# A change to a kernel

A Trainium2 kernel in Tile for eight cores. Each change is traced through the code before it is run; then its result is given, and at the end why.

## The inputs

From the reference program:

~~~python
D_MODEL = 2048
BATCH = 1
SEQ = 256
DEPTH = 2
GRID_W = 64
POOL_WINDOWS = (2, 4, 8, 16)
POOL_GROUPS = 4
POOL_GROUP_W = D_MODEL // 16
POOL_W = POOL_GROUPS * POOL_GROUP_W
ATT_HEAD_DIM = 128
ATT_HEADS = (D_MODEL - POOL_W) // ATT_HEAD_DIM
ATT_KV_HEADS = 4
ATT_GROUP = ATT_HEADS // ATT_KV_HEADS
Q_W = ATT_HEADS * ATT_HEAD_DIM
KV_W = ATT_KV_HEADS * ATT_HEAD_DIM
Q_BLOCK = 128
ROPE_THETA = 10000.0
AB_IN_W = POOL_W + Q_W + 2 * KV_W
AB_OUT_W = POOL_W + Q_W
MLSTM_HEADS = 8
MLSTM_HEAD_DIM = D_MODEL // MLSTM_HEADS
MLSTM_W = MLSTM_HEADS * MLSTM_HEAD_DIM
MLSTM_CHUNK = 64
C_IN_W = 4 * MLSTM_W + 4 * MLSTM_HEADS
FORGET_BIAS = 3.0
D_FF = 5632
CONV_WIDTH = 3
NORM_EPS = 1e-6
kernel_name = "hybrid_pool_gqa_mlstm_convffn_encoder"
_drawn_inputs = setup_float32
def setup_float32(seed: int = 0) -> dict:
    key = jax.random.key(0)
    ks = jax.random.split(key, 20)
    n_even = (DEPTH + 1) // 2
    n_odd = DEPTH // 2
    f32 = jnp.float32
    def dense(k, shape, fan_in):
        return jax.random.normal(k, shape, f32) * (fan_in ** -0.5)
    def gain(k, shape):
        return 1.0 + 0.02 * jax.random.normal(k, shape, f32)
    x = jax.random.normal(ks[0], (BATCH, SEQ, D_MODEL), f32)
    norm_mix = gain(ks[1], (DEPTH, D_MODEL))
    norm_ffn = gain(ks[2], (DEPTH, D_MODEL))
    w_in_ab = dense(ks[3], (n_even, D_MODEL, AB_IN_W), D_MODEL)
    pool_w = dense(ks[4], (n_even, POOL_GROUPS, POOL_GROUP_W, POOL_GROUP_W), POOL_GROUP_W)
    pool_scale = gain(ks[5], (n_even, POOL_W))
    q_norm = gain(ks[6], (n_even, ATT_HEAD_DIM))
    k_norm = gain(ks[7], (n_even, ATT_HEAD_DIM))
    w_out_ab = dense(ks[8], (n_even, AB_OUT_W, D_MODEL), AB_OUT_W)
    w_in_c = dense(ks[9], (n_odd, D_MODEL, C_IN_W), D_MODEL)
    gate_base = jnp.array([0.0, FORGET_BIAS, 0.0, FORGET_BIAS], f32)[None, :, None]
    b_gate_c = (gate_base + 0.1 * jax.random.normal(ks[10], (n_odd, 4, MLSTM_HEADS), f32)).reshape(
        n_odd, 4 * MLSTM_HEADS
    )
    h_norm_c = gain(ks[11], (n_odd, MLSTM_W))
    w_out_c = dense(ks[12], (n_odd, MLSTM_W, D_MODEL), MLSTM_W)
    w_up = dense(ks[13], (DEPTH, D_MODEL, 2 * D_FF), D_MODEL)
    conv_w = dense(ks[14], (DEPTH, CONV_WIDTH, 2 * D_FF), CONV_WIDTH)
    conv_b = 0.02 * jax.random.normal(ks[15], (DEPTH, 2 * D_FF), f32)
    w_down = dense(ks[16], (DEPTH, D_FF, D_MODEL), D_FF)
    return {
        "x": x,
        "norm_mix": norm_mix,
        "norm_ffn": norm_ffn,
        "w_in_ab": w_in_ab,
        "pool_w": pool_w,
        "pool_scale": pool_scale,
        "q_norm": q_norm,
        "k_norm": k_norm,
        "w_out_ab": w_out_ab,
        "w_in_c": w_in_c,
        "b_gate_c": b_gate_c,
        "h_norm_c": h_norm_c,
        "w_out_c": w_out_c,
        "w_up": w_up,
        "conv_w": conv_w,
        "conv_b": conv_b,
        "w_down": w_down,
    }
def setup_float32(seed=0):
    import zlib
    import numpy as np
    out = dict(_drawn_inputs(seed))
    spreads = {}
    factors = {'pool_scale': 4.151,
     'q_norm': 8.0,
     'k_norm': 8.0,
     'h_norm_c': 23.05,
     'norm_ffn': 3.138,
     'conv_b': 3.208}
    for name, (base, spread) in spreads.items():
        noise = np.random.default_rng([zlib.crc32(name.encode()), seed]).standard_normal(out[name].shape)
        drawn = base * np.exp(spread * noise) if base else spread * noise
        out[name] = jnp.asarray(drawn.astype(out[name].dtype))
    for name, factor in factors.items():
        out[name] = (out[name] * factor).astype(out[name].dtype)
    return out
def setup_inputs():
    return {k: jnp.asarray(v).astype(jnp.bfloat16) for k, v in setup_float32(0).items()}
~~~

## The kernel

This version passes the check below.

~~~python
import numpy as np
import ml_dtypes
import concourse.bass as bass
import concourse.tile as tile
from concourse import mybir
BF = mybir.dt.bfloat16
F32 = mybir.dt.float32
AF = mybir.ActivationFunctionType
OP = mybir.AluOpType
AX = mybir.AxisListType
ALL = ("core_a", "core_b", "hbm")
GROUPS = [list(range(8))]
S = 256
D = 2048
FS = 704
EPS = 1e-6
BIG = 1e30
DOWN = (((0, 0, 127), (1, 0, 129)), ((0, 0, 127), (1, 0, 65), (1, 65, 64)))
NT = (127, 129)
PIECES = ((0, 1, 2), (10,), (3, 4))
CHUNKS = ((0,), (1, 2))
def input_shard_spec():
    return {
        "w_out_ab": (None, None, ALL),
        "w_out_c": (None, None, ALL),
        "w_down": (None, None, ALL),
    }
def _tables():
    half, quarter = 64, 32
    inv = (1.0 / (np.float32(10000.0) ** (np.arange(0, half, 2, dtype=np.float32) / np.float32(half)))).astype(np.float32)
    t = np.arange(S)
    row = (t // 64).astype(np.float32)
    col = (t % 64).astype(np.float32)
    ar, ac = row[:, None] * inv[None], col[:, None] * inv[None]
    ang = np.concatenate([ar, ar, ac, ac], -1).astype(np.float32)
    cos, sin = np.cos(ang), np.sin(ang)
    sgn = np.ones((1, 128), np.float32)
    sgn[:, 0:32] = -1
    sgn[:, 64:96] = -1
    sins = sin * sgn
    rope = np.stack([cos.reshape(2, 128, 128), sins.reshape(2, 128, 128)], 0)
    rope = rope.transpose(2, 0, 1, 3).reshape(128, 512)
    i = np.arange(128)
    low = (i[:, None] <= i[None]).astype(np.float32)
    common = np.concatenate(
        [
            low,
            low.T,
            (1 - low) * BIG,
            (1 - low.T) * BIG,
        ],
        1,
    ).astype(np.float32)
    percore = np.zeros((8, 128, 10), np.float32)
    eye = np.zeros((8, 128, 128), ml_dtypes.bfloat16)
    ag = np.zeros((8, 2, 128, 256), ml_dtypes.bfloat16)
    for r in range(8):
        percore[r, :, r] = 1
        b = r % 2
        percore[r, :, 8] = b
        percore[r, :, 9] = 1 - b
        eye[r] = np.eye(128) * (1 - b)
        if b:
            w = (2, 4, 8, 16)[r // 2]
            m = np.zeros((S, S), np.float64)
            for tt in range(S):
                lo, hi = max(tt - w // 2, 0), min(tt + w // 2, S)
                m[lo:hi, tt] += 1.0 / (hi - lo)
                m[tt, tt] -= 1.0
            ag[r] = m.reshape(2, 128, 256)
    return rope.astype(np.float32), common, percore, eye, ag
def kernel(tc, ins, outs):
    nc = tc.nc
    V, A, G, T = nc.vector, nc.scalar, nc.gpsimd, nc.tensor
    out = outs[0]
    rope_np, common_np, percore_np, eyep_np, ag_np = _tables()
    d_rope = nc.inline_tensor(rope_np, name="c_rope")
    d_common = nc.inline_tensor(common_np, name="c_common")
    d_percore = nc.inline_tensor(percore_np.reshape(8 * 128, 10), name="c_percore")
    d_eyep = nc.inline_tensor(eyep_np.reshape(8 * 128, 128), name="c_eyep")
    d_ag = nc.inline_tensor(ag_np.reshape(8 * 256, 256), name="c_ag")
    d_idb = nc.inline_tensor(np.eye(128, dtype=ml_dtypes.bfloat16), name="c_idb")
    d_idf = nc.inline_tensor(np.eye(128, dtype=np.float32), name="c_idf")
    spid = nc.sync.partition_id()
    from contextlib import ExitStack
    es = ExitStack()
    es.enter_context(tc.manual_schedule(engines={mybir.EngineType.PE, mybir.EngineType.Pool, mybir.EngineType.DVE, mybir.EngineType.Activation}))
    sb = es.enter_context(tc.sbuf_pool(name="sb", bufs=1))
    pp = es.enter_context(tc.psum_pool(name="pp", bufs=8))
    def st(shape, dt=F32, name=None, **k):
        return sb.tile(shape, dt, name=name, **k)
    b_gath = [st([128, 8, 2, 128], BF, f"gath{c}") for c in range(2)]
    b_xa = [[st([128, 8, 1, 128], BF, f"xa{c}{m}") for m in range(2)] for c in range(2)]
    b_xm = st([128, 8, 2, 256], BF, "xm")
    b_sa = [[st([128, 8], F32, f"sa{l}{c}") for c in range(2)] for l in range(2)]
    b_sam = st([128, 8, 2], F32, "sam")
    b_al = [
        [st([128, 4, NT[c]] if p_[0] == 10 else [128, 8, len(p_), NT[c]], BF, f"al{i}{c}") for i, p_ in enumerate(PIECES)]
        for c in range(2)
    ]
    cc = es.enter_context(
        tc.collective(
            replica_groups=GROUPS,
            shared_outs=[t[:] for t in (*b_gath, *b_xa[0], *b_xa[1], b_xm, *b_sa[0], *b_sa[1], b_sam, *b_al[0], *b_al[1])],
            sems=34,
        )
    )
    sems = iter(cc.sems)
    def send(dst, src, pat="R p a f -> S p R a f", **sizes):
        sem = next(sems)
        kw = dict(sizes=sizes) if sizes else {}
        inc = cc.remote_dma_broadcast_einops(dst, src, remote_sem=sem, repeat=pat, **kw)
        cc.wait_inc(sem, inc, acquire=[dst])
    es0 = ExitStack()
    s0 = es0.enter_context(tc.sbuf_pool(name="s0", bufs=1))
    def s0t(shape, dt=F32, name=None, tag=None):
        return s0.tile(shape, dt, name=name, **(dict(tag=tag) if tag else {}))
    def ps(shape, dt=F32, name="ps"):
        return pp.tile(shape, dt, name=name, tag="ps")
    stream, small, window = [], [], [3]
    gated = []
    def pump(n, after):
        for k in range(min(n, len(gated))):
            wload(*gated.pop(0), after=after if k == 0 else None)
    def wload(dst, src, after=None):
        ins_ = nc.sync.dma_start(out=dst, in_=src)
        inst = getattr(ins_, "ins", ins_)
        stream.append(inst)
        if len(stream) > 16 + window[0]:
            tc.add_manual_dep(
                inst,
                stream[-1 - window[0]].name,
                mybir.DependencyInfo(mybir.DependencyClass.Sync, mybir.DependencyReason.DATA),
                reason="stream window",
            )
        if after is not None:
            tc.add_manual_dep(
                inst,
                getattr(after, "ins", after).name,
                mybir.DependencyInfo(mybir.DependencyClass.Sync, mybir.DependencyReason.DATA),
                reason="exchange first",
            )
        for _ in range(min(2 if len(small) > 8 else 1, len(small))):
            o_, i_ = small.pop(0)
            sm = nc.sync.dma_start(out=o_, in_=i_)
            if len(stream) > 32:
                tc.add_manual_dep(
                    getattr(sm, "ins", sm),
                    stream[-1 - window[0]].name,
                    mybir.DependencyInfo(mybir.DependencyClass.Sync, mybir.DependencyReason.DATA),
                    reason="stream window",
                )
    onesb = st([128, 128], BF, "onesb")
    V.memset(onesb[:], 1.0)
    onesf = st([128, 128], F32, "onesf")
    V.memset(onesf[:], 1.0)
    mhalf = st([128, 8], F32, "mhalf")
    V.memset(mhalf[:], -0.5)
    def rsqrt(o, i, n):
        G.tensor_tensor(o, i, mhalf[:, 0:n], OP.pow)
    def warm(n):
        p = ps([128, 128], name="warm")
        for i in range(n):
            T.matmul(p[:], lhsT=onesb[:], rhs=onesb[:], start=i == 0, stop=i == n - 1)
    idb = st([128, 128], BF, "idb")
    idf = st([128, 128], F32, "idf")
    x_sb = [s0t([128, 2, 1024], BF, f"x_sb{h}", tag=f"x_sb{h}") for h in range(2)]
    stg0 = s0t([16, 128], BF, "stg0")
    A.dma_start(out=stg0[:], in_=ins["norm_mix"][0, :].rearrange("(k p) -> k p", p=128))
    A.dma_start(out=idb[:], in_=d_idb[:, :])
    def load_x(i):
        nc.sync.dma_start(
            out=x_sb[i // 2][:, :, 512 * (i % 2) : 512 * (i % 2) + 512],
            in_=ins["x"][0, :, 512 * i : 512 * i + 512].rearrange("(t p) d -> p t d", p=128),
        )
    load_x(0)
    j_s = spid // 2
    b_s = spid % 2
    wab = ins["w_in_ab"]
    c0 = 512 + j_s * 384 + b_s * 256
    c1 = (1 - b_s) * (512 + j_s * 384 + 128) + b_s * (j_s * 128)
    ck = 2048 + j_s * 128
    cv_ = 2560 + j_s * 128
    cols = [nc.sync.snap(c) for c in (ck, cv_, c0, c1)]
    def sload(dst, src):
        small.append((dst, src))
    rowv = st([1, 544], BF, "rowv")
    sload(rowv[:, 0:128], ins["q_norm"][0:1, :])
    sload(rowv[:, 128:256], ins["k_norm"][0:1, :])
    rope = s0t([128, 2, 2, 128], F32, "rope")
    sload(rope[:].rearrange("p a b c -> p (a b c)"), d_rope[:, :])
    sload(idf[:], d_idf[:, :])
    pc = st([128, 10], F32, "pc")
    sload(pc[:], d_percore[bass.ds(spid * 128, 128), :])
    agm = s0t([128, 2, 256], BF, "agm")
    sload(agm[:], d_ag[bass.ds(spid * 256, 256), :].rearrange("(a p) t -> p a t", p=128))
    eyep = s0t([128, 128], BF, "eyep")
    sload(eyep[:], d_eyep[bass.ds(spid * 128, 128), :])
    pw = s0t([128, 128], BF, "pw")
    sload(pw[:], ins["pool_w"][0, bass.ds(j_s, 1), :, :].rearrange("a c d -> (a c) d"))
    x_own = st([128, 2, 256], BF, "x_own")
    sload(x_own[:], ins["x"][0, :, bass.ds(spid * 256, 256)].rearrange("(a p) d -> p a d", p=128))
    stg1 = st([7, 128], BF, "stg1")
    stgc = [st([11, 4, 128], BF, f"stgc{l}") for l in range(2)]
    gpid = nc.gpsimd.partition_id()
    for l in (-1, 0, 1):
        src = ins["norm_mix"][1, bass.ds(gpid * 256, 256)] if l < 0 else ins["norm_ffn"][l, bass.ds(gpid * 256, 256)]
        G.dma_start(out=stg1[2 + 2 * l : 4 + 2 * l, :], in_=src.rearrange("(m p) -> m p", p=128))
    gj = nc.gpsimd.snap(gpid // 2 * 128)
    G.dma_start(out=stg1[6:7, :], in_=ins["pool_scale"][0:1, bass.ds(gj, 128)])
    w_ab = st([128, 16, 512], BF, "w_ab", tag="w16")
    hold, small[:] = list(small), []
    for n in range(16):
        kg, i = (n // 2) % 4, n % 2 + 2 * (n // 8)
        wload(
            w_ab[:, 4 * kg : 4 * kg + 4, 128 * i : 128 * i + 128],
            wab[0, 512 * kg : 512 * kg + 512, bass.ds(cols[i], 128)].rearrange("(k p) c -> p k c", p=128),
        )
        if n in (1, 3, 5):
            load_x(1 + n // 2)
        if n == 3:
            small.extend(hold[:2])
        if n == 8:
            small.extend(hold[2:4])
    gofs = nc.sync.snap(spid * FS)
    vofs = nc.sync.snap(spid * FS + 5632)
    def load_conv(l):
        gofs, vofs = nc.gpsimd.snap(gpid * FS), nc.gpsimd.snap(gpid * FS + 5632)
        def sload(o_, i_):
            G.dma_start(out=o_, in_=i_)
        for gv, o in enumerate((gofs, vofs)):
            t5, h = slice(5 * gv, 5 * gv + 5), slice(64 * gv, 64 * gv + 64)
            cw, cb = ins["conv_w"], ins["conv_b"]
            sload(stgc[l][t5, 0:3, :], cw[l, :, bass.ds(o, 640)].rearrange("j (t c) -> t j c", c=128))
            sload(stgc[l][10:11, 0:3, h], cw[l, :, bass.ds(o + 640, 64)].rearrange("j (t c) -> t j c", t=1))
            sload(stgc[l][t5, 3, :], cb[l, bass.ds(o, 640)].rearrange("(t c) -> t c", c=128))
            sload(stgc[l][10:11, 3, h], cb[l, bass.ds(o + 640, 64)].rearrange("(t c) -> t c", t=1))
    small.extend(hold[4:])
    sload(rowv[:, 256:288], ins["b_gate_c"][0:1, :])
    load_conv(0)
    load_conv(1)
    wo0 = st([128, 16, 256], BF, "wo0", tag="wo")
    for j in range(4):
        wload(
            wo0[:, 4 * j : 4 * j + 3, :],
            ins["w_out_ab"][0, 128 * (4 + 3 * j) : 128 * (7 + 3 * j), :].rearrange("(k p) c -> p k c", p=128),
        )
    wload(
        wo0[:].rearrange("p (j t) c -> p j t c", t=4)[:, :, 3, :],
        ins["w_out_ab"][0, 0:512, :].rearrange("(k p) c -> p k c", p=128),
    )
    def load_up(l, ch, free=99):
        a, n = ((0, 384), (384, 320))[ch]
        w = st([128, 16, 2, n], BF, f"wup{ch}", tag=f"wup{ch}")
        for kg in range(4):
            for o in (gofs, vofs):
                o_ = nc.sync.snap(o + a)
                ld = (
                    w[:, 4 * kg : 4 * kg + 4, int(o is vofs), :],
                    ins["w_up"][l, 512 * kg : 512 * kg + 512, bass.ds(o_, n)].rearrange("(k p) c -> p k c", p=128),
                )
                if free > 0:
                    wload(*ld)
                else:
                    gated.append(ld)
                free -= 1
        return w
    def load_down(l):
        w = st([128, 8, 5, 256], BF, "wdn", tag="wdn")
        wr = st([128, 4, 256], BF, "wdr", tag="wdr")
        rows = ins["w_down"][l, :, :].rearrange("(r q) c -> r q c", q=FS)
        for r in range(8):
            sload(wr[16 * r : 16 * r + 16, :, :], rows[r, 640:704, :].rearrange("(p a) c -> p a c", a=4))
        for r in range(8):
            wload(w[:, r, :, :], rows[r, 0:640, :].rearrange("(t p) c -> p t c", p=128))
        return w, wr
    window[0] = 4
    wup0 = [load_up(0, 0, 6), load_up(0, 1, 0)]
    A.preload_act_table_set("exp_and_others")
    warm(24)
    p = ps([128, 16], BF, name="g0")
    T.transpose(p[:], stg0[:], idb[0:16, 0:16])
    g0 = st([128, 16], F32, "g0")
    V.tensor_copy(g0[:], p[:])
    xh = s0t([128, 16, 256], BF, "xh")
    xl = s0t([128, 16, 256], BF, "xl")
    def x_T(dg):
        p = ps([128, 2, 256], BF, name="xT")
        for i in range(2):
            o = 128 * ((2 * dg + i) % 8)
            for tt in range(2):
                T.transpose(p[:, i, 128 * tt : 128 * tt + 128], x_sb[dg // 4][:, tt, o : o + 128], idb[:])
        for i in range(2):
            dt = 2 * dg + i
            A.activation(xh[:, dt, :], p[:, i, :], AF.Identity, scale=g0[:, dt : dt + 1])
        for i in range(2):
            dt = 2 * dg + i
            V.scalar_tensor_tensor(xl[:, dt, :], p[:, i, :], g0[:, dt : dt + 1], xh[:, dt, :], OP.mult, OP.subtract)
    ssx = s0t([128, 2, 2], F32, "ssx")
    junk = s0t([128, 1024], BF, "junk", tag="junk")
    msx = s0t([128, 2], F32, "msx")
    rx = s0t([128, 2], F32, "rx")
    msxe = s0t([128, 2], F32, "msxe")
    pkv = [ps([128, 256], name=f"kv{tt}") for tt in range(2)]
    pq = [ps([128, 256], name=f"q{tt}") for tt in range(2)]
    def inproj(k, tt, q):
        sl = slice(128 * tt, 128 * tt + 128)
        p, o, n = (pq[tt], 256, 256) if q else (pkv[tt], 0, 128)
        hi = dict(lhsT=xh[:, k, sl], rhs=w_ab[:, k, o : o + 256], skip_group_check=True)
        lo = dict(lhsT=xl[:, k, sl], rhs=w_ab[:, k, o : o + n], skip_group_check=True)
        if k < 15:
            T.matmul(p[:], start=k == 0, stop=False, **hi)
        T.matmul(p[:, 0:n], start=False, stop=False, **lo)
        if k == 15:
            T.matmul(p[:], start=False, stop=True, **hi)
    rowb = st([128, 256], F32, "rowb")
    prow = ps([128, 256], name="rowb")
    x_T(0)
    x_T(1)
    warm(8)
    for dg in range(8):
        if dg in (1, 3, 4, 5):
            x_T(dg + 2)
        if dg == 6:
            T.matmul(prow[:], lhsT=onesb[0:1, :], rhs=rowv[:, 0:256], start=True, stop=True)
            V.tensor_copy(rowb[:], prow[:])
        for k in (2 * dg, 2 * dg + 1):
            for tt in range(2):
                inproj(k, tt, 0)
        if dg in (0, 2):
            x_T(dg + 2)
    def x_squares(h):
        for tt in range(2):
            A.activation(junk[:], x_sb[h][:, tt, :], AF.Square, accum_out=ssx[:, h, tt : tt + 1])
    x_squares(0)
    cosg = s0t([128, 2, 3, 128], F32, "cosg")
    sing = s0t([128, 2, 3, 128], F32, "sing")
    sc = 128.0**-0.5
    def rope_tables(u):
        for tt in range(2):
            gr = rowb[:, 0:128] if u < 2 else rowb[:, 128:256]
            f = 1.0 if u < 2 else sc
            V.scalar_tensor_tensor(cosg[:, tt, u, :], rope[:, 0, tt, :], f, gr, OP.mult, OP.mult)
            for a in range(2):
                V.scalar_tensor_tensor(
                    sing[:, tt, u, :].rearrange("p (h a c) -> p h a c", h=2, a=2)[:, :, a, :],
                    rope[:, 1, tt, :].rearrange("p (h a c) -> p h a c", h=2, a=2)[:, :, a, :],
                    f,
                    gr.rearrange("p (h a c) -> p h a c", h=2, a=2)[:, :, 1 - a, :],
                    OP.mult,
                    OP.mult,
                )
    def x_stat():
        V.tensor_tensor(msx[:], ssx[:, 0, :], ssx[:, 1, :], OP.add)
        V.tensor_scalar(msx[:], msx[:], 1.0 / D, EPS, OP.mult, OP.add)
        rsqrt(rx[:], msx[:], 2)
        V.tensor_scalar(msxe[:], msx[:], EPS, None, OP.mult)
    qT = s0t([128, 2, 256], F32, "qT")
    kT = s0t([128, 256], F32, "kT")
    uv = s0t([128, 2, 2, 128], BF, "uv")
    rq = s0t([128, 2, 3], F32, "rq")
    jk = s0t([128, 128], BF, "jk")
    def vw(z):
        return z.rearrange("p (u a c) -> p u a c", a=2, c=32)
    class Rope:
        def __init__(self, tt, us, src):
            self.tt, self.u0, self.n, self.src = tt, us[0], len(us), src
            n = self.n
            self.ssq = s0t([128, n], F32, f"ssq{tt}{n}")
            self.t1 = s0t([128, n, 128], F32, f"t1{tt}{n}")
            self.t2 = s0t([128, n, 128], F32, f"t2{tt}{n}")
        def squares(self):
            for u in range(self.n):
                A.activation(jk[:], self.src[:, 128 * u : 128 * u + 128], AF.Square, accum_out=self.ssq[:, u : u + 1])
        def mul1(self):
            V.tensor_tensor(
                self.t1[:].rearrange("p u c -> p (u c)"), self.src[:, 0 : 128 * self.n],
                cosg[:, self.tt, self.u0 : self.u0 + self.n].rearrange("p u c -> p (u c)"), OP.mult,
            )
        def mul2(self):
            for a in range(2):
                V.tensor_tensor(
                    vw(self.t2[:].rearrange("p u c -> p (u c)"))[:, :, a, :],
                    vw(self.src[:, 0 : 128 * self.n])[:, :, 1 - a, :],
                    vw(sing[:, self.tt, self.u0 : self.u0 + self.n].rearrange("p u c -> p (u c)"))[:, :, a, :],
                    OP.mult,
                )
            V.tensor_tensor(self.t1[:], self.t1[:], self.t2[:], OP.add)
        def rms(self):
            V.tensor_scalar(self.ssq[:], self.ssq[:], 1.0 / 128, msxe[:, self.tt : self.tt + 1], OP.mult, OP.add)
            rsqrt(rq[:, self.tt, self.u0 : self.u0 + self.n], self.ssq[:], self.n)
    def k_T():
        rk = [Rope(tt, (2,), pkv[tt]) for tt in range(2)]
        for r in rk:
            r.squares()
        x_squares(1)
        for r in rk:
            r.mul1()
            r.mul2()
        rope_tables(0)
        x_stat()
        for r in rk:
            r.rms()
        for tt in range(2):
            A.activation(uv[:, tt, 1, :], pkv[tt][:, 128:256], AF.Identity, scale=rx[:, tt : tt + 1])
        rope_tables(1)
        for tt in range(2):
            V.tensor_scalar(rk[tt].t1[:, 0, :], rk[tt].t1[:, 0, :], rq[:, tt, 2:3], None, OP.mult)
        return [r.t1 for r in rk]
    pkT = [None]
    def kT_pe(t1k):
        pkT[0] = ps([128, 2, 128], name="kT")
        for tt in range(2):
            T.transpose(pkT[0][:, tt, :], t1k[tt][:, 0, :], idf[:])
    def kT_out():
        V.tensor_copy(kT[:], pkT[0][:].rearrange("p t c -> p (t c)"))
    def q_T(tt, t1):
        pt_ = []
        for u in (1, 0):
            pt_.append(ps([128, 128], name="qT"))
            T.transpose(pt_[-1][:], t1[:, u, :], idf[:])
        V.tensor_copy(qT[:, 1, 128 * tt : 128 * tt + 128], pt_[0][:])
        A.activation(qT[:, 0, 128 * tt : 128 * tt + 128], pt_[1][:], AF.Copy)
    psc = [None, None]
    def scores(tq):
        psc[tq] = [None, None]
        for h in (1, 0):
            p = psc[tq][h] = ps([128, 256], name="scores")
            T.matmul(p[:], lhsT=qT[:, h, 128 * tq : 128 * tq + 128], rhs=kT[:], start=True, stop=True)
    rope_tables(2)
    t1k = k_T()
    for k in range(8):
        for tt in range(2):
            inproj(k, tt, 1)
    for k in range(8, 16):
        inproj(k, 0, 1)
    kT_pe(t1k)
    for k in range(8, 13):
        inproj(k, 1, 1)
    rq0, rq1 = (Rope(tt, (0, 1), pq[tt]) for tt in range(2))
    w2 = s0t([128, 128], BF, "w2")
    rq0.mul1()
    rq0.mul2()
    rq0.squares()
    kT_out()
    q_T(0, rq0.t1)
    rq0.rms()
    for k in range(13, 16):
        inproj(k, 1, 1)
    rq1.mul1()
    rq1.mul2()
    rq1.squares()
    A.activation(uv[:, 0, 0, :], pq[0][:, 128:256], AF.Identity, scale=rx[:, 0:1])
    scores(0)
    po = [ps([128, 128], name="poolatt") for _ in range(2)]
    def pool_mm(tq):
        for s_ in range(2):
            T.matmul(po[tq][:], lhsT=uv[:, s_, 0, :], rhs=agm[:, s_, 128 * tq : 128 * tq + 128], start=s_ == 0, stop=False)
    att_all = b_gath
    att = [st([128, 2, 128], BF, f"att{c}") for c in range(2)]
    mx = s0t([128, 2, 2], F32, "mx")
    nm = s0t([128, 2, 2], F32, "nm")
    sm = s0t([128, 2, 2], F32, "sm")
    rs = s0t([128, 2, 2], F32, "rs")
    P = [[s0t([128, 256], BF, f"P{tq}{h}") for h in range(2)] for tq in range(2)]
    PT = [[s0t([128, 2, 128], BF, f"PT{tq}{h}") for h in range(2)] for tq in range(2)]
    def row_max(tq, h):
        V.tensor_reduce(mx[:, tq, h : h + 1], psc[tq][h][:], AX.X, OP.max)
    def neg_max(tq, h):
        V.scalar_tensor_tensor(nm[:, tq, h : h + 1], mx[:, tq, h : h + 1], -1.0, rq[:, tq, h : h + 1], OP.mult, OP.mult)
    def exps(tq, h):
        A.activation(
            P[tq][h][:], psc[tq][h][:], AF.Exp, bias=nm[:, tq, h : h + 1], scale=rq[:, tq, h : h + 1],
            accum_out=sm[:, tq, h : h + 1],
        )
    def normalize(tq, h):
        V.reciprocal(rs[:, tq, h : h + 1], sm[:, tq, h : h + 1])
        if h:
            V.tensor_scalar(P[tq][h][:], P[tq][h][:], rs[:, tq, h : h + 1], pc[:, 9:10], OP.mult, OP.mult)
        else:
            V.tensor_scalar(P[tq][h][:], P[tq][h][:], rs[:, tq, h : h + 1], None, OP.mult)
    def transpose_P(tq, h):
        p = ps([128, 2, 128], BF, name=f"PT{h}")
        for s_ in range(2):
            T.transpose(p[:, s_, :], P[tq][h][:, 128 * s_ : 128 * s_ + 128], idb[:])
        V.tensor_copy(PT[tq][h][:], p[:])
    o1 = [s0t([128, 128], BF, f"o1{tq}") for tq in range(2)]
    def attend1(tq):
        for s_ in range(2):
            T.matmul(po[tq][:], lhsT=uv[:, s_, 1, :], rhs=PT[tq][1][:, s_, :], start=False, stop=s_ == 1)
        V.tensor_copy(o1[tq][:], po[tq][:])
    def attend0(tq):
        pa = ps([128, 128], name="att0")
        for s_ in range(2):
            T.matmul(pa[:], lhsT=uv[:, s_, 1, :], rhs=PT[tq][0][:, s_, :], start=s_ == 0, stop=s_ == 1)
        py = ps([128, 128], name="att1")
        T.matmul(py[:], lhsT=w2[:], rhs=o1[tq][:], start=True, stop=True)
        A.activation(att[tq][:, 0, :], pa[:], AF.Copy)
        i_ = V.tensor_scalar(att[tq][:, 1, :], py[:], sc2[:, 0:1], None, OP.mult)
        send(att_all[tq][:], att[tq][:])
        return i_
    pvec = ps([128, 7], BF, name="vec")
    T.transpose(pvec[:], stg1[:], idb[0:7, 0:7])
    vec = st([128, 7], F32, "vec")
    sc2 = s0t([128, 1], F32, "sc2")
    row_max(0, 1)
    neg_max(0, 1)
    exps(0, 1)
    q_T(1, rq1.t1)
    row_max(0, 0)
    neg_max(0, 0)
    exps(0, 0)
    rq1.rms()
    warm(4)
    scores(1)
    normalize(0, 1)
    V.tensor_copy(vec[:], pvec[:])
    V.scalar_tensor_tensor(w2[:], pw[:], pc[:, 8:9], eyep[:], OP.mult, OP.add)
    A.activation(uv[:, 1, 0, :], pq[1][:, 128:256], AF.Identity, scale=rx[:, 1:2])
    normalize(0, 0)
    V.scalar_tensor_tensor(sc2[:], vec[:, 6:7], pc[:, 8:9], pc[:, 9:10], OP.mult, OP.add)
    transpose_P(0, 1)
    pool_mm(0)
    pool_mm(1)
    row_max(1, 1)
    transpose_P(0, 0)
    neg_max(1, 1)
    attend1(0)
    row_max(1, 0)
    sent0 = attend0(0)
    neg_max(1, 0)
    pump(1, sent0)
    exps(1, 1)
    exps(1, 0)
    warm(12)
    normalize(1, 1)
    transpose_P(1, 1)
    warm(9)
    normalize(1, 0)
    transpose_P(1, 0)
    attend1(1)
    warm(5)
    pump(1, attend0(1))
    A.preload_act_table_set("silu_and_others")
    warm(3)
    xres = st([128, 2, 256], F32, "xres")
    xrg = st([128, 2, 256], F32, "xrg")
    class Chunk:
        def __init__(self, c, gcol_, n, l, seeded, gnext):
            self.c, self.g, self.n, self.l, self.seeded, self.gnext = c, gcol_, n, l, seeded, gnext
            self.sl = slice(128 * c, 128 * c + 128)
            self.xa, self.sa = b_xa[c], b_sa[l][c]
            self.msg = [st([128, 1, 128], BF, f"msg{n}{m}", tag=f"msg{c}{m}") for m in range(2)]
            self.sq = st([128, 2, 128], BF, f"sq{n}", tag=f"sqb{c}")
        def send_x(self, p):
            self.p = p
            for m in range(2):
                g = vec[:, self.g + m : self.g + m + 1]
                if self.seeded:
                    i_ = V.tensor_scalar(self.msg[m][:, 0, :], p[m][:], g, None, OP.mult)
                    A.activation(self.sq[:, m, :], p[m][:], AF.Square)
                else:
                    i_ = V.scalar_tensor_tensor(self.msg[m][:, 0, :], p[m][:], g, xrg[:, m, self.sl], OP.mult, OP.add)
                send(self.xa[m][:], self.msg[m][:])
            for m in range(2):
                if self.seeded:
                    A.activation(xres[:, m, self.sl], p[m][:], AF.Copy)
                else:
                    V.tensor_tensor(xres[:, m, self.sl], p[m][:], xres[:, m, self.sl], OP.add)
                    A.activation(self.sq[:, m, :], xres[:, m, self.sl], AF.Square)
            return i_
        def send_stat(self):
            pss = ps([128, 1], name="pss")
            for m in range(2):
                T.matmul(pss[:], lhsT=self.sq[:, m, :], rhs=onesb[:, 0:1], start=m == 0, stop=m == 1)
            ssm = st([128, 1], F32, f"ssm{self.n}", tag=f"ssm{self.c}")
            V.tensor_copy(ssm[:], pss[:])
            send(self.sa[:], ssm[:], "R p f -> S p (R f)")
            if self.gnext is not None:
                for m in range(2):
                    g = self.gnext + m
                    V.tensor_scalar(xrg[:, m, self.sl], xres[:, m, self.sl], vec[:, g : g + 1], None, OP.mult)
        def rstd(self):
            ss = st([128, 1], F32, f"ss{self.n}", tag=f"ss{self.c}")
            V.tensor_reduce(ss[:], self.sa[:], AX.X, OP.add)
            V.tensor_scalar(ss[:], ss[:], 1.0 / D, EPS, OP.mult, OP.add)
            self.rc = st([128, 1], F32, f"rc{self.n}", tag=f"rc{self.c}")
            rsqrt(self.rc[:], ss[:], 1)
        def bcast(self):
            pb = ps([128, 128], name="rb")
            T.matmul(pb[:], lhsT=self.rc[:].to_broadcast([128, 128]), rhs=idf[:], start=True, stop=True)
            self.rb = st([128, 128], F32, f"rb{self.n}", tag=f"rb{self.c}")
            return A.activation(self.rb[:], pb[:], AF.Copy)
    def out_proj(chunks, wo, src, seed, np_):
        def one(c, m):
            p = ps([128, 128], name="wout")
            if seed is not None:
                T.matmul(p[:], lhsT=seed[:, c, 128 * m : 128 * m + 128], rhs=idb[:], start=True, stop=False)
            for k in range(16):
                T.matmul(
                    p[:], lhsT=wo[:, k, 128 * m : 128 * m + 128], rhs=src[c][:, k // 2, k % 2, :],
                    start=seed is None and k == 0, stop=k == 15,
                )
            return p
        a = [one(0, 0), one(0, 1)]
        pump(np_, chunks[0].send_x(a))
        b = [one(1, 0)]
        chunks[0].send_stat()
        b.append(one(1, 1))
        pump(99, chunks[1].send_x(b))
        chunks[0].rstd()
    chunks = [Chunk(c, 2, f"f0{c}", 0, True, 0) for c in range(2)]
    out_proj(chunks, wo0, att_all, x_own, 0)
    assert not small
    wdn0 = load_down(0)
    es0.close()
    top = es.enter_context(tc.sbuf_pool(name="top", bufs=1, reuse_waits="tile"))
    qofs = nc.sync.snap(spid * 256)
    wgr = st([128, 16, 32], BF, "wgr")
    common = top.tile([128, 4, 128], F32, name="common")
    w_qk = st([128, 16, 2, 256], BF, "w_qk", tag="w16")
    w_vo = top.tile([128, 16, 2, 256], BF, name="w_vo")
    wo1 = st([128, 16, 256], BF, "wo1", tag="wo")
    sload(rowv[:, 288:544], ins["h_norm_c"][0:1, bass.ds(qofs, 256)])
    sload(common[:].rearrange("p a b -> p (a b)"), d_common[:, :])
    wload(wgr[:], ins["w_in_c"][0, :, 8192:8224].rearrange("(k p) c -> p k c", p=128))
    for i in range(4):
        for kg in range(4):
            wload(
                (w_qk, w_vo)[i // 2][:, 4 * kg : 4 * kg + 4, i % 2, :],
                ins["w_in_c"][0, 512 * kg : 512 * kg + 512, bass.ds(qofs + 2048 * i, 256)].rearrange("(k p) c -> p k c", p=128),
            )
    for kg in range(4):
        wload(
            wo1[:, 4 * kg : 4 * kg + 4, :],
            ins["w_out_c"][0, 512 * kg : 512 * kg + 512, :].rearrange("(k p) c -> p k c", p=128),
        )
    class FF:
        pass
    F_ = FF()
    def open_ff(l):
        F_.es = ExitStack()
        F_.p = F_.es.enter_context(tc.sbuf_pool(name=f"ff{l}", bufs=1, reuse_waits="tile"))
        F_.tmps = []
        for t in range(11):
            tm = F_.p.tile([128, 258], F32, name=f"tmp{l}_{t}")
            G.memset(tm[:, 0:1], 0.0)
            G.memset(tm[:, 257:258], 0.0)
            F_.tmps.append(tm)
    def fft(shape, dt, name, tag):
        return F_.p.tile(shape, dt, name=name, tag=tag)
    open_ff(0)
    def ffn(l, wup, wdn, chunks, out_fn):
        wd, wr = wdn
        cvec = st([128, 4, 11], F32, f"cvec{l}", tag="cvec")
        def conv_params():
            p = ps([128, 4, 12], BF, name="convw")
            for j in range(4):
                T.transpose(p[:, j, 0:11], stgc[l][:, j, :], idb[0:11, 0:11])
            V.tensor_copy(cvec[:], p[:, :, 0:11])
        def cv(j, t):
            return cvec[:, j, t : t + 1]
        def mm_up(c, t):
            xa = chunks[c].xa
            p = ps([128, 128], name=f"up{l}")
            order = [*range(0, 16, 2), *range(1, 16, 2)]
            for k in order:
                rhs = xa[k % 2][:, k // 2, 0, :]
                if t == 10:
                    for gv in range(2):
                        T.matmul(p[64 * gv : 64 * gv + 64, :], lhsT=wup[1][:, k, gv, 256:320], rhs=rhs, start=k == 0, stop=k == 15)
                else:
                    ch = int(t % 5 > 2)
                    o = 128 * (t % 5 - 3 * ch)
                    T.matmul(p[:], lhsT=wup[ch][:, k, t // 5, o : o + 128], rhs=rhs, start=k == 0, stop=k == 15)
            return p
        def st_mult(e):
            tmp, c = F_.tmps[e.t], e.c
            V.tensor_tensor(tmp[:, 1 + 128 * c : 129 + 128 * c], e.p[:], chunks[c].rb[:], OP.mult)
        def st_conv0(e):
            a, n, t = 1 + 127 * e.c, NT[e.c], e.t
            e.y = F_.p.tile([128, 129], F32, name=f"y{l}{e.c}{t}", tag="y", bufs=7)
            A.activation(e.y[:, 0:n], F_.tmps[t][:, a : a + n], AF.Identity, scale=cv(1, t), bias=cv(3, t))
        def st_conv(e):
            a, n, t, y = 1 + 127 * e.c, NT[e.c], e.t, e.y
            tmp = F_.tmps[t]
            V.scalar_tensor_tensor(y[:, 0:n], tmp[:, a - 1 : a - 1 + n], cv(0, t), y[:, 0:n], OP.mult, OP.add)
            V.scalar_tensor_tensor(y[:, 0:n], tmp[:, a + 1 : a + 1 + n], cv(2, t), y[:, 0:n], OP.mult, OP.add)
        def st_silu(e):
            np_, n = (64 if e.t == 10 else 128), NT[e.c]
            e.th = F_.p.tile([128, 129], F32, name=f"th{l}{e.c}{e.t}", tag="th", bufs=4)
            A.activation(e.th[0:np_, 0:n], e.y[0:np_, 0:n], AF.Silu)
            if e.t == 10:
                e.yv = F_.p.tile([64, 129], F32, name=f"yvr{l}{e.c}", tag="yvr", bufs=2)
                A.activation(e.yv[:, 0:n], e.y[64:128, 0:n], AF.Copy)
        def st_gate(e, yv):
            np_, n = (64 if e.t == 10 else 128), NT[e.c]
            V.tensor_tensor(e.dst, e.th[0:np_, 0:n], yv[0:np_, 0:n], OP.mult)
            if e.send is not None:
                i, own = e.send
                if PIECES[i][0] == 10:
                    send(b_al[e.c][i][:], own[:], "R (p a) f -> S (R p) a f", a=4)
                else:
                    send(b_al[e.c][i][:], own[:])
        class Step:
            pass
        steps = []
        for c, i in [(c, i) for ch in CHUNKS for c in range(2) for i in ch]:
                pc_ = PIECES[i]
                own = fft([64, NT[c]] if pc_[0] == 10 else [128, len(pc_), NT[c]], BF, f"a{i}{l}{c}", f"a{i}{c}")
                for jx, t in enumerate(pc_):
                    for t_ in (t,) if t == 10 else (t, t + 5):
                        e = Step()
                        e.c, e.t, e.send = c, t_, None
                        if t_ == 10 or t_ < 5:
                            e.dst = own[:] if t == 10 else own[:, jx, :]
                            if jx == len(pc_) - 1:
                                e.send = (i, own)
                        steps.append(e)
        lead = 2
        for k in range(lead):
            steps[k].p = mm_up(0, steps[k].t)
            if k == 0:
                conv_params()
                chunks[1].send_stat()
        chunks[0].bcast()
        for k in range(len(steps) + 3):
            if k + lead < len(steps):
                e = steps[k + lead]
                e.p = mm_up(e.c, e.t)
            if k == 1:
                chunks[1].rstd()
            if k == 3:
                chunks[1].bcast()
            if k < len(steps):
                st_mult(steps[k])
            if 0 <= k - 1 < len(steps):
                st_conv(steps[k - 1])
            if k < len(steps):
                st_conv0(steps[k])
            if 0 <= k - 1 < len(steps) and (steps[k - 1].t == 10 or steps[k - 1].t < 5):
                st_silu(steps[k - 1])
            if 0 <= k - 2 < len(steps):
                e = steps[k - 2]
                if e.t == 10:
                    st_gate(e, e.yv)
                elif e.t >= 5:
                    st_gate(steps[k - 3], e.y)
        res, late = [], []
        for c, a0, n in DOWN[l]:
            al = b_al[c]
            pm = [ps([128, n], name=f"down{l}") for _ in range(2)]
            parts = []
            for i, pc_ in enumerate(PIECES):
                if pc_[0] == 10:
                    parts.append([(wr, (a,), al[i][:, a, a0 : a0 + n]) for a in range(4)])
                else:
                    parts.append([(wd, (r, t), al[i][:, r, jx, a0 : a0 + n]) for r in range(8) for jx, t in enumerate(pc_)])
            if c == 0:
                ops = [(m, *o) for part in parts for m in range(2) for o in part]
            else:
                ops = [(m, *o) for m in range(2) for part in parts for o in part]
            left = [len(ops) // 2] * 2
            for i, (m, w_, ix, a_) in enumerate(ops):
                left[m] -= 1
                T.matmul(
                    pm[m][:], lhsT=w_[(slice(None), *ix, slice(128 * m, 128 * m + 128))], rhs=a_,
                    start=left[m] == len(ops) // 2 - 1, stop=left[m] == 0,
                )
                if i == 20 and late:
                    late.pop()()
            f = out_fn(c, a0, n, pm)
            if f is not None:
                late.append(f)
        while late:
            late.pop()()
    xm, sam = b_xm, b_sam
    sqm = st([128, 2, 256], BF, "sqm")
    ssmm = st([128, 2], F32, "ssmm")
    def mix_prep():
        gt = top.tile([128, 64, 8], F32, name="gt")
        V.tensor_tensor(
            gt[:], wgr[:].rearrange("p k (g h) -> p (k g) h", h=8), pc[:, 0:8].unsqueeze(1).to_broadcast([128, 64, 8]), OP.mult
        )
        with nc.allow_low_precision(reason="one non-zero term"):
            V.tensor_reduce(wg[:].rearrange("p k g -> p (k g)"), gt[:], AX.X, OP.add)
        p = ps([128, 32], name="bg")
        T.matmul(p[:], lhsT=onesb[0:1, :], rhs=rowv[:, 256:288], start=True, stop=True)
        V.tensor_tensor(bgt[:], p[:].rearrange("p (g h) -> p g h", h=8), pc[:, 0:8].unsqueeze(1).to_broadcast([128, 4, 8]), OP.mult)
        V.tensor_reduce(bgb[:], bgt[:], AX.X, OP.add)
        p = ps([128, 256], name="hnb")
        T.matmul(p[:], lhsT=onesb[0:1, :], rhs=rowv[:, 288:544], start=True, stop=True)
        V.tensor_scalar(hn[:], p[:], 0.5, None, OP.mult)
        G.tensor_copy(top_b[:], common[:, 0:2, :])
    wg = top.tile([128, 16, 4], BF, name="wg")
    bgt = top.tile([128, 4, 8], F32, name="bgt")
    bgb = top.tile([128, 4], F32, name="bgb")
    hn = top.tile([128, 256], F32, name="hn")
    top_b = top.tile([128, 2, 128], BF, name="top_b")
    zer = top.tile([128, 256], F32, name="zer")
    V.memset(zer[:], 0.0)
    def mix_send(c, a0, n, pm):
        if c:
            mix_prep()
        sl = slice(127 * c, 127 * c + n)
        msg = st([128, 2, n], BF, f"mmsg{c}")
        for m in range(2):
            V.scalar_tensor_tensor(msg[:, m, :], pm[m][:], vec[:, m : m + 1], xrg[:, m, sl], OP.mult, OP.add)
        send(xm[:, :, :, sl], msg[:])
        for m in range(2):
            V.tensor_tensor(xres[:, m, sl], pm[m][:], xres[:, m, sl], OP.add)
            A.activation(sqm[:, m, sl], xres[:, m, sl], AF.Square)
    def mix_stat():
        pss = ps([128, 2], name="pssm")
        for tt in range(2):
            for m in range(2):
                T.matmul(pss[:, tt : tt + 1], lhsT=sqm[:, m, 128 * tt : 128 * tt + 128], rhs=onesb[:, 0:1], start=m == 0, stop=m == 1)
        V.tensor_copy(ssmm[:], pss[:])
        send(sam[:], ssmm[:], "R p f -> S p R f")
        for m in range(2):
            V.tensor_scalar(xrg[:, m, :], xres[:, m, :], vec[:, 4 + m : 5 + m], None, OP.mult)
    pqk = [[ps([128, 256], name=f"qk{i}{m}") for m in range(2)] for i in range(2)]
    def qk_mm(c, i, ms=(0, 1)):
        sl = slice(127 * c, 127 * c + NT[c])
        for m in ms:
            for k in range(16):
                T.matmul(
                    pqk[i][m][:, sl], lhsT=w_qk[:, k, i, 128 * m : 128 * m + 128], rhs=xm[:, k // 2, k % 2, sl],
                    start=k == 0, stop=k == 15, skip_group_check=True,
                )
    ffn(0, wup0, wdn0, chunks, mix_send)
    qk_mm(0, 0)
    mix_stat()
    qk_mm(0, 1)
    window[0] = 4
    wup1 = [load_up(1, 0), load_up(1, 1, 0)]
    window[0] = 3
    F_.es.close()
    mxes = ExitStack()
    mx_pool = mxes.enter_context(tc.sbuf_pool(name="mx", bufs=1, reuse_waits="tile"))
    def mt(shape, dt=F32, name=None):
        return mx_pool.tile(shape, dt, name=name)
    A.preload_act_table_set("natural_log_exp_and_others")
    ss = mt([128, 2], F32, "ssm")
    V.tensor_reduce(ss[:], sam[:].rearrange("p r t -> p t r"), AX.X, OP.add)
    V.tensor_scalar(ss[:], ss[:], 1.0 / D, EPS, OP.mult, OP.add)
    rc = mt([128, 2], F32, "rcm")
    rsqrt(rc[:], ss[:], 2)
    irc = mt([128, 2], F32, "irc")
    V.tensor_tensor(irc[:], ss[:], rc[:], OP.mult)
    def xs(k, tt):
        return xm[:, k // 2, k % 2, 128 * tt : 128 * tt + 128]
    pg = ps([128, 2, 4], name="gates")
    for tt in range(2):
        for k in range(16):
            T.matmul(pg[:, tt, :], lhsT=xs(k, tt), rhs=wg[:, k, :], start=k == 0, stop=k == 15)
    qk_mm(1, 0)
    gates = mt([128, 2, 4], F32, "gates")
    for tt in range(2):
        V.scalar_tensor_tensor(gates[:, tt, :], pg[:, tt, :], rc[:, tt : tt + 1], bgb[:], OP.mult, OP.add)
    rch = mt([128, 2], F32, "rch")
    V.tensor_scalar(rch[:], rc[:], 0.5, None, OP.mult)
    gv = gates[:].rearrange("p t (d g) -> p t d g", g=2)
    lf = mt([128, 2, 2], F32, "lf")
    l1 = mt([128, 2, 2], F32, "l1")
    A.activation(lf[:], gv[:, :, :, 1], AF.Abs)
    A.activation(lf[:], lf[:], AF.Exp, scale=-1.0)
    A.activation(lf[:], lf[:], AF.Ln, bias=1.0)
    A.preload_act_table_set("exp_and_others")
    V.tensor_scalar(l1[:], gv[:, :, :, 1], 0.0, None, OP.min)
    V.tensor_tensor(lf[:], l1[:], lf[:], OP.subtract)
    lf3 = mt([128, 2, 2, 2], BF, "lf3")
    V.tensor_copy(lf3[:, :, :, 0], lf[:])
    V.tensor_tensor(lf3[:, :, :, 1], lf[:], lf3[:, :, :, 0], OP.subtract)
    qk_mm(1, 1, (0,))
    pf = ps([128, 2, 2, 2], name="F")
    lowb, lowTb = top_b[:, 0, :], top_b[:, 1, :]
    T.matmul(pf[:, 0, 0, :], lhsT=lowb, rhs=lf3[:, 0, 0, :], start=True, stop=True)
    T.matmul(pf[:, 0, 1, :], lhsT=lowb, rhs=lf3[:, 1, 0, :], start=True, stop=False)
    T.matmul(pf[:, 0, 1, :], lhsT=onesb[:], rhs=lf3[:, 0, 0, :], start=False, stop=True)
    T.matmul(pf[:, 1, 1, :], lhsT=lowTb, rhs=lf3[:, 1, 1, :], start=True, stop=True)
    T.matmul(pf[:, 1, 0, :], lhsT=lowTb, rhs=lf3[:, 0, 1, :], start=True, stop=False)
    T.matmul(pf[:, 1, 0, :], lhsT=onesb[:], rhs=lf3[:, 1, 1, :], start=False, stop=True)
    Fc = mt([128, 2, 2], F32, "Fc")
    V.tensor_reduce(Fc[:], pf[:], AX.X, OP.add)
    ac = mt([128, 2, 2], F32, "ac")
    V.tensor_tensor(ac[:], gv[:, :, :, 0].rearrange("p t d -> p d t"), Fc[:], OP.subtract)
    ac2 = mt([128, 2, 2, 2], BF, "ac2")
    V.tensor_copy(ac2[:, 0], ac[:])
    V.tensor_tensor(ac2[:, 1], ac[:], ac2[:, 0], OP.subtract)
    qk = mt([128, 2, 2, 256], BF, "qk")
    def qk_evict(i):
        for m in range(2):
            if i == 0:
                V.tensor_scalar(qk[:, i, m, :], pqk[i][m][:], 1.0 / 16, None, OP.mult)
            else:
                V.tensor_copy(qk[:, i, m, :], pqk[i][m][:])
    qk_evict(0)
    qk_mm(1, 1, (1,))
    pab = ps([128, 2, 256], name="aB")
    for d_ in range(2):
        for tt in range(2):
            for i in range(2):
                T.matmul(
                    pab[:, d_, 128 * tt : 128 * tt + 128], lhsT=ac2[:, i, d_, tt : tt + 1].to_broadcast([128, 128]), rhs=idb[:],
                    start=i == 0, stop=i == 1,
                )
    va = mt([128, 2, 256], BF, "va")
    og = mt([128, 2, 256], F32, "og")
    Mr = mt([128, 2, 256], F32, "Mr")
    qk_evict(1)
    V.tensor_tensor_scan(Mr[:, 0, :], pab[:, 0, :], zer[:], 0.0, OP.max, OP.max)
    V.tensor_tensor_scan(Mr[:, 1, ::-1], pab[:, 1, ::-1], zer[:], 0.0, OP.max, OP.max)
    Md = mt([128, 4, 128], F32, "Md")
    for d_ in range(2):
        G.tensor_tensor(
            Md[:, 2 * d_ : 2 * d_ + 2, :], Mr[:, d_, :].rearrange("p (t c) -> p t c", t=2),
            idf[:].unsqueeze(1).to_broadcast([128, 2, 128]), OP.mult,
        )
    def vo_mm(tt, i, at=None):
        p = ps([128, 256], name="vo")
        for k in range(16):
            if at is not None and k == 11:
                at()
            T.matmul(p[:], lhsT=xs(k, tt), rhs=w_vo[:, k, i, :], start=k == 0, stop=k == 15)
        return p
    pv = [vo_mm(0, 0)]
    Mk = mt([128, 2, 2, 128], F32, "Mk")
    for d_ in range(2):
        V.tensor_tensor(
            Mk[:, d_], Mr[:, d_, :].rearrange("p (t c) -> p t c", t=2), common[:, 2 + d_, :].unsqueeze(1).to_broadcast([128, 2, 128]), OP.add
        )
    E = mt([128, 2, 2, 256], F32, "E")
    A.activation(E[:, 0, 0, 128:256], Mr[:, 0, 128:256], AF.Exp, scale=-1.0, bias=ac[:, 0, 0:1])
    A.activation(E[:, 1, 1, 0:128], Mr[:, 1, 0:128], AF.Exp, scale=-1.0, bias=ac[:, 1, 1:2])
    for d_ in range(2):
        for s_ in range(2):
            A.activation(E[:, d_, s_, 128 * s_ : 128 * s_ + 128], Mk[:, d_, s_, :], AF.Exp, scale=-1.0, bias=ac[:, d_, s_ : s_ + 1])
    A.activation(va[:, 0, :], pv[0][:], AF.Identity, scale=rc[:, 0:1])
    pP = ps([128, 2, 256], name="P")
    for s_ in range(2):
        for m in range(2):
            T.matmul(pP[:, s_, :], lhsT=qk[:, 1, m, 128 * s_ : 128 * s_ + 128], rhs=qk[:, 0, m, :], start=m == 0, stop=m == 1)
    emm = mt([128, 2, 2], F32, "emm")
    V.tensor_reduce(emm[:].rearrange("p d t -> p (d t)"), Md[:], AX.X, OP.add)
    V.tensor_tensor(emm[:], Fc[:], emm[:], OP.add)
    A.activation(emm[:], emm[:], AF.Exp, scale=-1.0)
    sc_ = mt([128, 2, 2, 256], BF, "sc")
    rng = {(0, 0): slice(0, 256), (1, 0): slice(0, 128), (1, 1): slice(0, 256), (0, 1): slice(128, 256)}
    for (d_, s_), r_ in rng.items():
        V.scalar_tensor_tensor(sc_[:, d_, s_, r_], pP[:, s_, r_], rc[:, s_ : s_ + 1], E[:, d_, s_, r_], OP.mult, OP.mult)
    V.tensor_tensor(emm[:], emm[:], irc[:].unsqueeze(1).to_broadcast([128, 2, 2]), OP.mult)
    pv.append(vo_mm(1, 0))
    A.activation(va[:, 1, :], pv[1][:], AF.Identity, scale=rc[:, 1:2])
    srcs = {(0, 0): (0,), (0, 1): (0, 1), (1, 0): (0, 1), (1, 1): (1,)}
    pd = ps([128, 2, 2], name="den")
    pns = []
    for tt in range(2):
        for d_ in range(2):
            for i, s_ in enumerate(srcs[d_, tt]):
                T.matmul(
                    pd[:, tt, d_ : d_ + 1], lhsT=sc_[:, d_, s_, 128 * tt : 128 * tt + 128], rhs=onesb[:, 0:1],
                    start=i == 0, stop=i == len(srcs[d_, tt]) - 1,
                )
    for tt in range(2):
        p = ps([128, 2, 256], name="num")
        for d_ in range(2):
            for i, s_ in enumerate(srcs[d_, tt]):
                T.matmul(
                    p[:, d_, :], lhsT=sc_[:, d_, s_, 128 * tt : 128 * tt + 128], rhs=va[:, s_, :],
                    start=i == 0, stop=i == len(srcs[d_, tt]) - 1,
                )
        pns.append(p)
    dn = mt([128, 2, 2], F32, "dn")
    V.scalar_tensor_tensor(dn[:], pd[:], -1.0, emm[:].rearrange("p d t -> p t d"), OP.mult, OP.max)
    V.tensor_tensor(dn[:], pd[:], dn[:], OP.max)
    V.reciprocal(dn[:], dn[:])
    y_all = b_gath
    ssh = mt([128, 2], F32, "ssh")
    hs = mt([128, 2, 256], F32, "hs")
    rh = [mt([128, 1], F32, f"rh{tt}") for tt in range(2)]
    yn = [mt([128, 256], BF, f"yn{tt}") for tt in range(2)]
    def h_sum(tt):
        A.activation(hs[:, tt, :], pns[tt][:, 0, :], AF.Copy, scale=dn[:, tt, 0:1])
        V.scalar_tensor_tensor(hs[:, tt, :], pns[tt][:, 1, :], dn[:, tt, 1:2], hs[:, tt, :], OP.mult, OP.add)
    def h_norm(tt):
        jh = mt([128, 256], BF, f"jh{tt}")
        A.activation(jh[:], hs[:, tt, :], AF.Square, accum_out=ssh[:, tt : tt + 1])
        V.tensor_scalar(rh[tt][:], ssh[:, tt : tt + 1], 1.0 / 256, EPS, OP.mult, OP.add)
        rsqrt(rh[tt][:], rh[tt][:], 1)
    def h_scale(tt):
        V.scalar_tensor_tensor(hs[:, tt, :], hs[:, tt, :], rh[tt][:, 0:1], hn[:], OP.mult, OP.mult)
    def o_gate(tt, p_):
        A.activation(og[:, tt, :], p_[:], AF.Tanh, scale=rch[:, tt : tt + 1])
        V.scalar_tensor_tensor(yn[tt][:], og[:, tt, :], 1.0, hs[:, tt, :], OP.add, OP.mult)
    def y_out(tt):
        p = ps([128, 2, 128], BF, name="yT")
        for m in range(2):
            T.transpose(p[:, m, :], yn[tt][:, 128 * m : 128 * m + 128], idb[:])
        yT = mt([128, 2, 128], BF, f"yT{tt}")
        V.tensor_copy(yT[:], p[:])
        send(y_all[tt][:], yT[:])
    h_sum(0)
    h_norm(0)
    h_sum(1)
    po0 = vo_mm(0, 1)
    h_scale(0)
    o_gate(0, po0)
    h_norm(1)
    po1 = vo_mm(1, 1, lambda: y_out(0))
    h_scale(1)
    warm(8)
    o_gate(1, po1)
    A.preload_act_table_set("silu_and_others")
    y_out(1)
    warm(10)
    chunks = [Chunk(c, 4, f"f1{c}", 1, False, None) for c in range(2)]
    window[0] = 6
    out_proj(chunks, wo1, y_all, None, 0)
    wdn1 = load_down(1)
    def final(c, a0, n, pm):
        g0_ = 127 * c + a0
        fb = fft([128, 2, n], BF, f"fb{g0_}", f"fb{g0_}")
        for m in range(2):
            V.tensor_tensor(fb[:, m, :], pm[m][:], xres[:, m, g0_ : g0_ + n], OP.add)
        fin = fft([n, 256], BF, f"fin{g0_}", f"fin{g0_}")
        fin_all = (b_xm if c and a0 else b_gath[c])[0:n].rearrange("p r a f -> p (r a f)")[:, 0:2048]
        fin_all = fin_all.rearrange("p (r f) -> p r f", r=8)
        def rest():
            p = ps([128, 256], BF, name="fin")
            for m in range(2):
                T.transpose(p[0:n, 128 * m : 128 * m + 128], fb[:, m, :], idb[:])
            V.tensor_copy(fin[:], p[0:n, :])
            send(fin_all, fin[:], "R p f -> S p R f")
            nc.sync.dma_start(out=out[0, g0_ : g0_ + n, :].rearrange("p (r c) -> p r c", c=256), in_=fin_all)
        return rest
    mxes.close()
    open_ff(1)
    ffn(1, wup1, wdn1, chunks, final)
    F_.es.close()
    es.close()
~~~

## The check

Each version is built for the chip and then run in the instruction-level simulator with its race detector on. The run must end, and the outputs must be finite and agree with the reference within bounds. A version can fail by a data race, a semaphore race, a deadlock, NaN or inf, wrong values, a read of memory that it has not written, or a refusal by the build. The simulator fills memory that was never written with NaN and refuses most reads of bytes that still belong to an earlier tile. Tile gives a tile its slot at its first write; tiles of one tag take their slots in the order in which the code first writes them, while other ready work may be reordered; a deadlock over slots is found when the kernel is built.

## Change 1, to the kernel above

~~~diff
--- before.py
+++ after.py
@@ -529,7 +529,7 @@
     row_max(1, 0)
     sent0 = attend0(0)
     neg_max(1, 0)
-    pump(1, sent0)
+    pump(2, sent0)
     exps(1, 1)
     exps(1, 0)
     warm(12)
@@ -540,7 +540,7 @@
     transpose_P(1, 0)
     attend1(1)
     warm(5)
-    pump(1, attend0(1))
+    attend0(1)
     A.preload_act_table_set("silu_and_others")
     warm(3)
     xres = st([128, 2, 256], F32, "xres")
~~~

### Trace

1. The diff, hunk by hunk.
   - Hunk 1: `pump(1, sent0)` becomes `pump(2, sent0)`. It touches the `gated` list, the `stream` list and its window edges, and the weight tile of tag `wup0`.
   - Hunk 2: `pump(1, attend0(1))` becomes a bare `attend0(1)`. The same matmuls, copies and `send` are traced; one weight load and its manual edge leave this place.

2. What is in `gated`? `load_up(0, 0, 6)` makes 4×2 = 8 loads. `free` runs 6, 5, …, 1 for the first six, which go through `wload`; the last two (`kg` = 3, gate and value) are appended. `load_up(0, 1, 0)` appends all 8. So `gated` holds 10 entries, and entries 0 and 1 both write `wup0[0][:, 12:16, 0 or 1, :]`.

3. Pops by hand.
   - Before: the first pump takes entry 0 and the second takes entry 1. In `out_proj`, `pump(np_, ...)` with `np_` = 0 takes none, and `pump(99, ...)` takes the last 8.
   - After: the first pump takes entries 0 and 1, `out_proj` takes none and then the same 8.
   
   Every load is still traced once, in the same relative order, and the list is empty before `ffn` reads `wup`.

4. Which edges does entry 1 have now? `after=after if k == 0 else None` gives entry 0 the edge on `sent0` and entry 1 none. The stream count is 16 (`w_ab`) + 5 (`wo0`) + 6 = 27 before the pump, so entry 0 is index 27 and entry 1 is index 28. With `window[0]` = 4, `len(stream) > 20` holds. Index 27 waits on index 23 and index 28 on index 24, both traced earlier. The later ones keep their indices: 29 waits on 25, 32 on 28. No edge points forward.

5. Could entry 1, now free of the wait on `attend0(1)`, overwrite live bytes? Its destination is a slice of a tile in pool `sb`, whose tag `wup0` has no earlier user; `wup1`'s load of that tag comes only after `ffn(0, ...)`. `sb` stays open to the end, so the bytes are not those of `s0`. Entry 0 and entry 1 write different values of the `int(o is vofs)` index, hence disjoint bytes. As the Trainium skill's DMA page says, two DMAs on one engine are not ordered; with disjoint bytes no order is required.

6. Is the read ordered after the load? In `mm_up`, `lhsT=wup[ch][:, k, t // 5, o : o + 128]` reads the tile, traced well after the pump, so Tile records the read-after-write and waits on that DMA's completion. The removed edge named a DVE instruction and guarded no bytes: its reason string is `"exchange first"`, and `attend0(1)` writes only `o1`-derived PSUM and `att[1]`, not `wup`.

7. Does the earlier `wload` shift a small load past a reader? `small` receives `hold[:2]` and `hold[2:4]` during the `w_ab` loop, drained at n = 4, 5 and n = 9, 10. Then come 5 from `hold[4:]` and the gate bias, 6 in all; `load_conv` uses its own inner `sload` on `G`. The 5 `wo0` loads and the first `load_up` load pop one each, leaving none. Entries 0 and 1 therefore pop nothing, and `assert not small` still finds an empty list.

8. A slot or queue cycle? The first write of `wup0` is an ungated load and that of `wup1` is still in `pump(99, ...)`; first-write order is unchanged. On the sync queue, index 28 used to wait for the DVE instruction of `attend0(1)` and of its manual edges now keeps only the one on index 24. Even if it stands behind index 27, that one waits on `sent0`, which needs loads already traced (`pw`, `eyep`, `pc`, `w_ab`) and nothing from entry 1. The graph loses an edge, and no cycle can close through it.

9. Does `attend0(1)` lose anything as a bare call? Its body still runs `send(att_all[tq][:], att[tq][:])`, taking the next of the 34 semaphores in the same sequence. Only the returned instruction goes unused. No operand, shape or tile size differs, so no space or legality question arises.

10. Weighing: the change moves one prefetch earlier and takes away a pacing edge. The riskiest new access is entry 1's DMA into `wup0[0][:, 12:16, 1, :]` while the second attention chunk is still computing. It closes on the tag's first use in `w = st([128, 16, 2, n], BF, f"wup{ch}", tag=f"wup{ch}")` and on the tracked read in `mm_up`. The forecast is a pass, with only timing affected.

Verdict before the run: it passes the check (chance of passing: 95 in 100).

### Result

The version passed the check.

## Why change 1 passed

A near version read memory that it had not written, or went out of bounds:

~~~text
concourse.bass_interp.WorkerFailure: Worker process crashed during simulation: 1 (exit code 1), 2 (exit code 1), 3 (exit code 1), 4 (exit code 1), 5 (exit code 1), 6 (exit code 1), 7 (exit code 1), 8 (exit code 1)
Worker 1 raised RuntimeError: Attempt to read data for sbuf tensor gath1_105 (id: 7) accessed memory that's uninitialized
(The other workers' errors are in this exception's `raised`, and on stderr.)
~~~

From that version to this one:

~~~diff
--- before.py
+++ after.py
@@ -541,4 +541,5 @@
     attend1(1)
     warm(5)
+    attend0(1)
     A.preload_act_table_set("silu_and_others")
     warm(3)
~~~

The change's second hunk could most easily have broken the exchange of the second attention chunk. `pump(1, attend0(1))` did two jobs: its argument ran the attention tail, and the pump released one weight load. The new version moves the load up but keeps the bare `attend0(1)`, whose body still ends in `send(att_all[tq][:], att[tq][:])` with `tq` = 1. That send is the only writer of `gath1` before `out_proj` reads it through `src[c][:, k // 2, k % 2, :]` for `c` = 1.

The near version differs by exactly that line. Every worker crashed, and the one whose error is printed read the sbuf tensor `gath1_105`, "uninitialized". The reader is likely the `k` = 0 matmul of `one(1, 0)`, the one after its seed matmul, which reads only `x_own` and `idb`; the message names only the tensor. The deciding rule is the check's own: memory never written may not be read, here as an operand of an ordinary matmul. With the call present, `cc.wait_inc(sem, inc, acquire=[dst])` also makes this core's later reads of `gath1` wait for the count, though it holds no engine itself.

The moved load is safe too: with 27 stream entries before the pump and entry 0 ahead of it, it has index 28, waits on index 24, and writes a slice of the fresh `wup0` tile that `mm_up` reads much later. The removed edge guarded none of its bytes.

On a chip. No chip run of this version is shown, and a pass in the simulator leaves that open.

The trace in hindsight. The forecast was right. Step 9 decided it: the bare call still runs its send. Steps 3 to 5 rightly closed the moved load; recounted, there are 10 gated loads, 27 stream entries before the pump, and 6 small loads drained by 6 pops. Step 6 has a false aside: "`attend0(1)` writes only `o1`-derived PSUM and `att[1]`". It also fills `pa` from `uv` and `PT[1][0]`, and its send writes `gath1` on the receivers. None of these is `wup`, so the step's conclusion stands. Step 10 named the moved DMA as the riskiest access; the near version's message shows the kept call carried the larger risk. The pass leaves no doubt open in the trace.

To carry over. When a call nested as another call's argument is pulled apart, check that its side effects, here a send that is the only writer of a gathered buffer, still run before the first read. Then check whether the dropped ordering edge guarded any bytes.
